# A change to a kernel

A Trainium2 kernel in Tile for eight cores. Each change is traced through the code before it is run; then its result is given, and at the end why.

## The inputs

From the reference program:

~~~python
D_MODEL = 1024
BATCH = 1
SEQ = 512
DEPTH = 1
HEAD_DIM = 64
A_HEADS = 8
A_KV_HEADS = 2
A_WINDOW = 128
B_HEADS = 8
B_KV_GROUPS = 2
CMP_BLOCK = 32
CMP_STRIDE = 16
CMP_HIDDEN = 256
SLC_BLOCK = 64
SLC_TOPK = 16
NSA_WINDOW = 512
NUM_BUCKETS = 32
MAX_DISTANCE = 128
D_FF = 2816
CONV_WIDTH = 3
Q_BLOCK = 128
EPS = 1e-6
NEG = -1e30
BIG = 1e30
A_Q_DIM = A_HEADS * HEAD_DIM
A_KV_DIM = A_KV_HEADS * HEAD_DIM
B_Q_DIM = B_HEADS * HEAD_DIM
B_KV_DIM = B_KV_GROUPS * HEAD_DIM
B_GATE_DIM = 3 * B_HEADS
IN_SPLITS = (A_Q_DIM, A_KV_DIM, A_KV_DIM, B_Q_DIM, B_KV_DIM, B_KV_DIM, B_KV_DIM, B_KV_DIM, B_KV_DIM, B_KV_DIM, B_GATE_DIM, D_MODEL, D_MODEL)
IN_DIM = sum(IN_SPLITS)
IN_OFFSETS = tuple(int(o) for o in np.cumsum(IN_SPLITS)[:-1])
kernel_name = 'hybrid_swa_nsa_convffn'
_drawn_inputs = setup_float32
def setup_float32(seed: int = 0) -> dict:
    key = jax.random.key(0)
    ks = jax.random.split(key, 20)
    f32 = jnp.float32
    def nrm(k, shape, scale):
        return jax.random.normal(k, shape, f32) * scale
    L, D = DEPTH, D_MODEL
    cmp_in = CMP_BLOCK * HEAD_DIM
    return {
        'x': nrm(ks[0], (BATCH, SEQ, D), 1.0),
        'norm_mix': 1.0 + nrm(ks[1], (L, D), 0.02),
        'w_in': nrm(ks[2], (L, D, IN_DIM), D ** -0.5),
        'attn_sinks': nrm(ks[3], (L, A_HEADS), 0.5),
        'cmp_pos_k': nrm(ks[4], (L, CMP_BLOCK, HEAD_DIM), 0.1),
        'cmp_w1_k': nrm(ks[5], (L, cmp_in, CMP_HIDDEN), cmp_in ** -0.5),
        'cmp_w2_k': nrm(ks[6], (L, CMP_HIDDEN, HEAD_DIM), CMP_HIDDEN ** -0.5),
        'cmp_pos_v': nrm(ks[7], (L, CMP_BLOCK, HEAD_DIM), 0.1),
        'cmp_w1_v': nrm(ks[8], (L, cmp_in, CMP_HIDDEN), cmp_in ** -0.5),
        'cmp_w2_v': nrm(ks[9], (L, CMP_HIDDEN, HEAD_DIM), CMP_HIDDEN ** -0.5),
        'w_up_a': nrm(ks[10], (L, A_Q_DIM, D), A_Q_DIM ** -0.5),
        'w_up_b': nrm(ks[11], (L, B_Q_DIM, D), B_Q_DIM ** -0.5),
        'w_out': nrm(ks[12], (L, D, D), D ** -0.5),
        'norm_ffn': 1.0 + nrm(ks[13], (L, D), 0.02),
        'w_ffn_in': nrm(ks[14], (L, D, 2 * D_FF), D ** -0.5),
        'conv_w': nrm(ks[15], (L, CONV_WIDTH, 2 * D_FF), CONV_WIDTH ** -0.5),
        'conv_b': nrm(ks[16], (L, 2 * D_FF), 0.01),
        'w_ffn_out': nrm(ks[17], (L, D_FF, D), D_FF ** -0.5),
        'rel_bias_table': nrm(ks[18], (NUM_BUCKETS, A_HEADS + B_HEADS), 0.5),
        'norm_final': 1.0 + nrm(ks[19], (D,), 0.02),
    }
def setup_float32(seed=0):
    import zlib
    import numpy as np
    out = dict(_drawn_inputs(seed))
    spreads = {}
    factors = {'norm_mix': 8.0,
     'attn_sinks': 51.86,
     'cmp_pos_k': 8.0,
     'cmp_pos_v': 10.525,
     'norm_ffn': 3.65,
     'conv_b': 7.658,
     'norm_final': 8.065}
    for name, (base, spread) in spreads.items():
        noise = np.random.default_rng([zlib.crc32(name.encode()), seed]).standard_normal(out[name].shape)
        drawn = base * np.exp(spread * noise) if base else spread * noise
        out[name] = __import__('jax').numpy.asarray(drawn.astype(out[name].dtype))
    for name, factor in factors.items():
        out[name] = (out[name] * factor).astype(out[name].dtype)
    return out
def setup_inputs():
    return {k: jnp.asarray(v).astype(jnp.bfloat16) for k, v in setup_float32(0).items()}
~~~

## The kernel

This version passes the check below. Parts that the changes do not touch are left out, as marked.

~~~python
import dataclasses
import math
import numpy as np
import ml_dtypes
from concourse import bass, mybir
AF = mybir.ActivationFunctionType
ALU = mybir.AluOpType
AX = mybir.AxisListType
BF = mybir.dt.bfloat16
F32 = mybir.dt.float32
HF = mybir.dt.float16
I32 = mybir.dt.int32
# ... lines 13 to 21 left out
def _constants():
    bf = ml_dtypes.bfloat16
    eye = np.eye(128, dtype=np.float32)
    anti = eye[::-1].copy()
    anti31 = np.zeros((128, 32), np.float32)
# ... lines 27 to 29 left out
    sel8 = (p[:, None] == p[None, :] % 8).astype(np.float32)
    cb = np.concatenate([eye, anti, anti31, sel8], axis=1).astype(bf)
    c64 = (p[:, None] % 64 == p[None, :] % 64).astype(np.float32) / 1024
    c8 = (p[:, None] // 8 == p[None, :] // 8).astype(np.float32) / 1024
    rows = (p >= 31).astype(np.float32)[:, None]
    cf = np.concatenate([c64, c8, rows], axis=1).astype(np.float32)
    oh = np.zeros((33, 2048), np.float32)
# ... lines 37 to 52 left out
        call = getattr(self._engine, name)
        def pinned(*args, **kwargs):
            return self._tc.keep_in_program_order(call(*args, **kwargs))
        return pinned
def kernel(tc, ins, outs):
    nc = tc.nc
    cb_np, cf_np, oh_np = _constants()
    cb_d = nc.inline_tensor(cb_np, "const_cb")
    cf_d = nc.inline_tensor(cf_np, "const_cf")
# ... lines 62 to 70 stand in the diff
    w_in = ins["w_in"][0].rearrange("(k p) n -> p k n", p=128)
    with (
        tc.sbuf_pool(name="c", bufs=1) as cp,
        tc.sbuf_pool(name="w", bufs=2) as wp,
        tc.sbuf_pool(name="w4", bufs=4) as wp4,
        tc.psum_pool(name="mm", bufs=4) as pmm,
        tc.psum_pool(name="pt", bufs=2) as ppt,
        tc.psum_pool(name="py", bufs=1) as ppy,
        tc.psum_pool(name="sm", bufs=1) as psm,
    ):
        every1 = cp.tile([128, 8, 512], HF, name="every1")
        gall = cp.tile([128, 8, 128], BF, name="gall")
        hidall = cp.tile([128, 8, 32], HF, name="hidall")
        yall = cp.tile([128, 8, 64], BF, name="yall")
        h2all = [cp.tile([128, 8, 8, 32], BF, name=f"h2all{h}") for h in range(2)]
        rsall = [cp.tile([128, 8, 128], BF, name=f"rsall{r}") for r in range(4)]
        ogall = [cp.tile([128, 8, 128], BF, name=f"ogall{r}") for r in range(4)]
        shared = [every1[:], gall[:], hidall[:], yall[:]] + [t[:] for t in h2all + rsall + ogall]
        zero = cp.tile([128, 512], BF, name="zero")
        DVE.memset(zero[:], 0.0)
# ... lines 91 to 135 stand in the diff
        gcol = cp.tile([128, 16], F32, name="gcol")
        identf = cp.tile([128, 128], F32, name="identf")
        ident16 = cp.tile([128, 128], HF, name="ident16")
        rbc = cp.tile([128, 512], F32, name="rbc")
        psr = psm.tile([128, 512], F32, name="sm")
        DVE.tensor_copy(identf[:], ident)
        DVE.tensor_copy(ident16[:], ident)
        def spread_rstd(t):
            PE.matmul(psr[:, 128 * t:128 * t + 128], lhsT=rstd[:, t:t + 1].to_broadcast([128, 128]), rhs=identf[:], start=True, stop=True)
        def gcols(o):
            ps = ppt.tile([128, 1024], BF, name="pst")
            PE.transpose(ps[:, 0:8], par[:, o // 8, :], ident[0:8, 0:8])
            DVE.tensor_copy(gcol[:, o:o + 8], ps[:, 0:8])
        for t in range(4):
            junk = wp.tile([128, 1024], BF, name="junk")
            ACT.activation(junk[:], xt[t][:], AF.Square, accum_out=ssq[:, t:t + 1])
            POOL.tensor_scalar(rstd[:, t:t + 1], ssq[:, t:t + 1], 1.0 / 1024, EPS, ALU.mult, ALU.add)
            POOL.tensor_tensor(rstd[:, t:t + 1], rstd[:, t:t + 1], half[:], ALU.pow)
            ps = ppt.tile([128, 1024], BF, name="pst")
            for k in range(8):
                PE.transpose(ps[:, 128 * k:128 * k + 128], xt[t][:, 128 * k:128 * k + 128], ident)
            DVE.tensor_copy(hT[:, :, 128 * t:128 * t + 128], ps[:].rearrange("p (k t) -> p k t", k=8))
            if t == 1:
                gcols(0)
# ... lines 160 to 167 stand in the diff
            for k in range(8):
                PE.matmul(psk[:], lhsT=wkvg[:, k, :], rhs=hT[:, k, :], start=k == 0, stop=k == 7)
                if k in (1, 3):
                    spread_rstd(2 + k // 2)
            ACT.copy(rbc[:], psr[:])
            mykv = cp.tile([128, 512], HF, name="mykv")
# ... lines 174 to 202 stand in the diff
            wfi = cp.tile([128, 8, 704], BF, name="wfi")
            wfo = cp.tile([128, 3, 1024], BF, name="wfo")
            cf = cp.tile([128, 257], F32, name="cf")
            c64, c8, rowmask = cf[:, 0:128], cf[:, 128:256], cf[:, 256:257]
            cw = cp.tile([4, 704], BF, name="cw")
            nf8 = cp.tile([8, 128], BF, name="nf8")
            xown = cp.tile([128, 512], BF, name="xown")
            wo = ins["w_out"][0].rearrange("(k p) n -> p k n", p=128)
            wf = ins["w_ffn_in"][0].rearrange("(k p) n -> p k n", p=128)
# ... lines 212 to 222 stand in the diff
            base = scr[:, :]
            def over(offset, ap):
                return bass.AP(tensor=base.tensor, offset=offset, ap=ap)
            SP.dma_start(out=biasA[:, 0:256], in_=over(640, [[1, 128], [1, 256]]))
            with nc.allow_non_contiguous_dma(reason="sink column"):
# ... lines 228 to 241 stand in the diff
            DVE.tensor_copy(posT[:], ps[:, 0:32])
            psh = [pmm.tile([128, 512], F32, name="ps") for _ in range(2)]
            hb = cp.tile([128, 1], F32, name="hb")
            for p in range(32):
                for i in range(2):
                    sl = slice(64 * i, 64 * i + 64)
                    PE.matmul(psh[i][sl, 32:33], lhsT=w1[sl, p, :], rhs=posT[sl, p:p + 1], start=p == 0, stop=p == 31)
# ... lines 249 to 288 stand in the diff
                n = 4 * len(slots)
                for i in range(n):
# ... lines 291 to 296 stand in the diff
            yps = ppy.tile([128, 512], F32, name="py")
            st = {}
            def stage_s(b, qt):
                q = slice(128 * qt, 128 * qt + 128)
                sps = pmm.tile([128, 512], F32, name="ps")
                if b == 0:
                    k0 = max(qt - 1, 0)
                    nb = qt + 1 - k0
                    n = 128 * nb + 1
                    PE.matmul(sps[:, n - 1:n], lhsT=anti, rhs=biasA[:, 256:257], start=True, stop=True)
                    PE.matmul(sps[:, 0:n - 1], lhsT=anti, rhs=biasA[:, 257 - n:256], start=True, stop=False)
                    rows, slot = slice(0, 64), 0
                else:
                    k0 = 0
                    nb = qt + 1
                    n = 128 * nb
                    PE.matmul(sps[:, 0:n], lhsT=anti, rhs=biasB[:, 512 - n:512], start=True, stop=False)
                    rows, slot = slice(64, 128), 1 + b
                PE.matmul(sps[:, 0:128 * nb], lhsT=qT[rows, q], rhs=kv[rows, slot, 128 * k0:128 * (k0 + nb)], start=False, stop=True)
                DVE.tensor_reduce(nmax[:, b, qt:qt + 1], sps[:, 0:n], axis=AX.X, op=ALU.max, negate=True)
                pr = wp4.tile([128, 512], HF, name="pr")
                ACT.activation(pr[:, 0:n], sps[:, 0:n], AF.Exp, bias=nmax[:, b, qt:qt + 1], accum_out=sums[:, b, qt:qt + 1])
                st[b, qt] = (k0, nb, pr)
            def scaled_ident(b, qt):
                dg = wp4.tile([128, 128], HF, name="dg")
                if b < 3:
                    DVE.reciprocal(rs[:, b, qt:qt + 1], sums[:, b, qt:qt + 1])
                if b == 0:
# ... lines 325 to 331 stand in the diff
                dg = st[b, qt, "d"]
                pst = ppt.tile([128, 512], F32, name="pst")
# ... lines 334 to 340 stand in the diff
                st[b, qt] = (k0, nb, prT)
            def stage_v(b, qt):
                k0, nb, prT = st[b, qt]
                o = yps[0:64, 128 * qt:128 * qt + 128] if b == 0 else yps[64:128, 128 * qt:128 * qt + 128]
                for i in range(nb):
                    PE.matmul(o, lhsT=V[:, 4 * b + k0 + i, :], rhs=prT[:, 128 * i:128 * i + 128],
                              start=i == 0 and (b == 0 or (b, qt) == (2, 0)), stop=i == nb - 1 and (b == 0 or (b, qt) == (1, 3)))
# ... lines 348 to 361 stand in the diff
            vc = cp.tile([32, 64], HF, name="vc")
            lcs = cp.tile([128, 4, 31], F32, name="lcs")
            pc = cp.tile([128, 4, 31], HF, name="pc")
# ... lines 365 to 371 stand in the diff
                psv = pmm.tile([128, 512], F32, name="ps")
                for jj in range(4):
                    PE.matmul(psv[0:31, 0:64], lhsT=hsel[64:128, jj, 0:31], rhs=w2[64:128, jj, :], start=jj == 0, stop=jj == 3)
                ACT.mul(vc[0:31, :], psv[0:31, 0:64], 0.5)
            def cmp_s():
                psx = pmm.tile([128, 512], F32, name="ps")
                for qt in range(4):
                    q = slice(128 * qt, 128 * qt + 128)
                    PE.matmul(psx[:, 32 * qt:32 * qt + 31], lhsT=biasC[:, q], rhs=anti31[0:31, 0:31], start=True, stop=False)
                    PE.matmul(psx[:, 32 * qt:32 * qt + 31], lhsT=qT[64:128, q], rhs=kc[64:128, 0:31], start=False, stop=True)
                lc = psx[:, 0:128].rearrange("p (t c) -> p t c", c=32)[:, :, 0:31]
                DVE.tensor_reduce(nmax[:, 3, :], lc, axis=AX.X, op=ALU.max, negate=True)
                DVE.tensor_tensor(lcs[:], lc, nmax[:, 3, :].unsqueeze(2).to_broadcast([128, 4, 31]), ALU.add)
                ACT.activation(pc[:], lcs[:], AF.Exp)
            def cmp_d():
                DVE.tensor_reduce(sums[:, 3, :], pc[:], axis=AX.X, op=ALU.add)
                DVE.reciprocal(rs[:, 3, :], sums[:, 3, :])
                for qt in range(4):
                    scaled_ident(3, qt)
            def cmp_t():
                pst = ppt.tile([128, 512], F32, name="pst")
                for qt in range(4):
                    PE.matmul(pst[0:31, 128 * qt:128 * qt + 128], lhsT=pc[:, qt, :], rhs=st[3, qt, "d"][:], start=True, stop=True)
                ACT.copy(pcT[0:31, :], pst[0:31, :])
# ... lines 396 to 413 stand in the diff
            cc.wait_inc(S[1], inc, acquire=[gall[:]])
            dummy2 = cp.tile([128, 1], F32, name="dummy2")
            def keep_warm(n):
                psw = psm.tile([128, 512], F32, name="sm")
                for _ in range(n):
                    PE.matmul(psw[:, 0:256], lhsT=zero[:, 0:128], rhs=zero[:, 0:256], start=True, stop=True)
            yT = cp.tile([128, 512], BF, name="yT")
            DVE.tensor_copy(yT[:, 0:256], yps[:, 0:256])
            ACT.copy(yT[:, 256:512], yps[:, 256:512])
            inc = cc.remote_dma_broadcast_einops(
                yall[:], yT[:], remote_sem=S[3], rearrange="R p (H S f) -> S p R (H f)", sizes={"f": 32, "H": 2})
            cc.wait_inc(S[3], inc, acquire=[yall[:]])
            hold(wout[0:1, 2, 0:1], yT[0:1, 0:1])
            SP.dma_start(out=wout[:, 2:5, :], in_=wo[:, 2:5, :])
            SP.dma_start(out=wout[:, 5:8, :], in_=wo[:, 5:8, :])
            SP.dma_start(out=wfi[:, :, 0:352], in_=wf[:, :, ds(352 * pid, 352)])
            SP.dma_start(out=wfi[:, :, 352:704], in_=wf[:, :, ds(2816 + 352 * pid, 352)])
            ACT.activation(dummy2[:], yT[:, 511:512], AF.Silu)
            ps = ppt.tile([128, 1024], BF, name="pst")
            cts = [(0, 128), (128, 128), (256, 96), (352, 128), (480, 128), (608, 96)]
            ccol = cp.tile([128, 6, 4], F32, name="ccol")
            DVE.memset(ccol[:], 0.0)
            for i, (o, n) in enumerate(cts):
                PE.transpose(ps[0:n, 4 * i:4 * i + 4], cw[:, o:o + n], ident[0:4, 0:4])
            for i0 in (0, 3):
                DVE.tensor_copy(ccol[:, i0:i0 + 2, :], ps[:, 4 * i0:4 * i0 + 8].rearrange("p (a b) -> p a b", b=4))
                DVE.tensor_copy(ccol[0:96, i0 + 2, :], ps[0:96, 4 * i0 + 8:4 * i0 + 12])
            psf = psm.tile([128, 512], F32, name="sm")
# ... lines 442 to 448 stand in the diff
            po = ppy.tile([128, 512], F32, name="py")
            for ch in range(2):
                cs = slice(4 * ch, 4 * ch + 4)
                pu = [pmm.tile([128, 512], F32, name="ps") for _ in range(2)]
                for c in range(4 * ch, 4 * ch + 4):
                    for r in range(8):
                        for a in range(2):
                            sl = slice(64 * a, 64 * a + 64)
                            PE.matmul(pu[a][:, 64 * (c % 4):64 * (c % 4) + 64], lhsT=wup[sl, r, 128 * c:128 * c + 128], rhs=yall[sl, r, :], start=r == 0, stop=r == 7)
                for a, m in ((0, ma), (1, mb)):
                    DVE.scalar_tensor_tensor(m[:, cs], gall[:, cs, 64 * a:64 * a + 64], 1.0, pu[a][:, 0:256].rearrange("p (c t) -> p c t", c=4), ALU.add, ALU.mult)
                DVE.tensor_tensor(mt[:, cs], ma[:, cs], mb[:, cs], ALU.add)
            for k in range(8):
                for hf in range(2):
                    PE.matmul(po[64 * hf:64 * hf + 64, :], lhsT=mt[:, k, :], rhs=wout[:, k, 512 * hf:512 * hf + 512], start=k == 0, stop=k == 7)
            x2 = cp.tile([128, 512], F32, name="x2")
            DVE.scalar_tensor_tensor(x2[:], po[:], 0.5, xown[:], ALU.mult, ALU.add)
            def row_rstd(src, cmat, name):
                junk = wp.tile([128, 1024], BF, name="junk")
# ... lines 468 to 474 stand in the diff
                s3 = cp.tile([128, 1], F32, name=name + "c")
                POOL.tensor_tensor(s3[:], s2[:], half[:], ALU.pow)
                return s3
            keep_warm(8)
            r2 = row_rstd(x2[:], c64, "n2")
            keep_warm(6)
            h2 = cp.tile([128, 512], BF, name="h2")
            DVE.tensor_scalar(h2[:], x2[:], r2[:], None, ALU.mult)
            pst = ppt.tile([128, 1024], BF, name="pst")
            for c in range(4):
                PE.transpose(pst[:, 128 * c:128 * c + 128], h2[:, 128 * c:128 * c + 128], ident)
            v = pst[:, 0:512].rearrange("p (c h H f) -> p h H c f", c=4, h=2, H=2)
            for H in range(2):
                h2s = cp.tile([128, 8, 32], BF, name=f"h2s{H}")
                for h in range(2):
                    DVE.tensor_tensor(h2s[:, 4 * h:4 * h + 4, :], v[:, h, H],
                                      gcol[:, 8 + 4 * h:12 + 4 * h].unsqueeze(2).to_broadcast([128, 4, 32]), ALU.mult)
                inc = cc.remote_dma_broadcast_einops(h2all[H][:], h2s[:], remote_sem=S[4 + H], repeat="R p k f -> S p R k f")
                cc.wait_inc(S[4 + H], inc, acquire=[h2all[H][:]])
            keep_warm(20)
            hold(wfo[0:1, 0, 0:1], h2s[0:1, 0, 0:1])
            SP.dma_start(out=wfo[:, 0:2, :], in_=wfod[0:256, :].rearrange("(c p) n -> p c n", p=128))
            SP.dma_start(out=wfo[0:96, 2, :], in_=wfod[256:352, :])
            for hf in range(2):
                SP.dma_start(out=xscr[:, 512 * hf:512 * hf + 512], in_=x2[64 * hf:64 * hf + 64, :])
            x2r = cp.tile([128, 4, 128], F32, name="x2r")
            xb = xscr[:, :]
            SP.dma_start(out=x2r[:], in_=bass.AP(tensor=xb.tensor, offset=0, ap=[[128, 128], [16384, 4], [1, 128]]))
# ... lines 503 to 570 stand in the diff
~~~

## The check

Each version is built for the chip and then run in the instruction-level simulator with its race detector on. The run must end, and the outputs must be finite and agree with the reference within bounds. A version can fail by a data race, a semaphore race, a deadlock, NaN or inf, wrong values, a read of memory that it has not written, or a refusal by the build. The simulator fills memory that was never written with NaN and refuses most reads of bytes that still belong to an earlier tile. Tile gives a tile its slot at its first write; tiles of one tag take their slots in the order in which the code first writes them, while other ready work may be reordered; a deadlock over slots is found when the kernel is built. The race detector takes semaphore waits and drains, with what follows from them, as order. Queue order serves between TensorE's matmuls and transposes, except in the row-tile case below; on another engine it does not order a compute instruction's write after an earlier compute instruction's read, whatever the distance. It also counts as data races, when nothing orders them, two engines on one PSUM bank and 32-partition quadrant, reads included; two matmuls from different row tiles of one tiling mode into one bank and quadrant; and two Pool instructions in which different Q7 cores both read or both write the same 16 partitions, the cores being counted from each operand's start partition. A wait on an engine's compute instruction covers its earlier compute instructions. Most reads of SBUF or PSUM bytes last written under another tensor's name are refused, padding included.

## Change 1, to the kernel above

~~~diff
--- before.py
+++ after.py
@@ -62,9 +62,6 @@
     oh_d = nc.inline_tensor(oh_np, "const_oh")
     scr = nc.dram_tensor("scr_bias", [2, 2048], BF)
     xscr = nc.dram_tensor("scr_x2", [64, 1024], F32)
-    pid = nc.partition_id()
-    g = pid // 4
-    j = pid % 4
     ds = bass.ds
     ACT, DVE, PE, SP, POOL = (_InOrder(tc, e) for e in (nc.scalar, nc.vector, nc.tensor, nc.sync, nc.gpsimd))
     x = ins["x"][0]
@@ -91,45 +88,45 @@
         psw = psm.tile([128, 512], F32, name="sm")
         for i in range(8):
             PE.matmul(psw[:], lhsT=zero[:, 0:128], rhs=zero[:], start=True, stop=True)
+        cb = cp.tile([128, 416], BF, name="cb")
+        SP.dma_start(out=cb[:, 0:128], in_=cb_d[:, 0:128])
+        ident, anti, anti31, sel8 = cb[:, 0:128], cb[:, 128:256], cb[:, 256:288], cb[:, 288:416]
+        xt = [cp.tile([128, 1024], BF, name=f"xt{t}") for t in range(4)]
+        for t in range(4):
+            SP.dma_start(out=xt[t][:], in_=x[128 * t:128 * t + 128, :])
+        par = cp.tile([8, 2, 128], BF, name="par")
+        ACT.dma_start(out=par[:, 0, :], in_=ins["norm_mix"][0].rearrange("(k p) -> k p", p=128))
         dummy = cp.tile([128, 2], F32, name="dummy")
         DVE.memset(dummy[:], 0.0)
         tab = cp.tile([33, 2], BF, name="tab")
         DVE.memset(tab[32:33, :], NEGV)
-        cb = cp.tile([128, 416], BF, name="cb")
-        SP.dma_start(out=cb[:, 0:128], in_=cb_d[:, 0:128])
-        ident, anti, anti31, sel8 = cb[:, 0:128], cb[:, 128:256], cb[:, 256:288], cb[:, 288:416]
-        xt = [cp.tile([128, 1024], BF, name=f"xt{t}") for t in range(4)]
-        par = cp.tile([8, 2, 128], BF, name="par")
-        ACT.dma_start(out=par[:, 0, :], in_=ins["norm_mix"][0].rearrange("(k p) -> k p", p=128))
-        for t in range(4):
-            (ACT if t == 2 else SP).dma_start(out=xt[t][:], in_=x[128 * t:128 * t + 128, :])
+        ACT.activation(dummy[:, 1:2], dummy[:, 0:1], AF.Exp)
+        half = cp.tile([128, 1], F32, name="half")
+        POOL.memset(half[:], -0.5)
+        pid = nc.partition_id()
+        g = pid // 4
+        j = pid % 4
         off = 512 + 64 * g + 256 * j + 512 * ((j + 3) // 4)
         swap = 128 * (j // 2)
         wkv = cp.tile([128, 8, 128], BF, name="wkv")
         SP.dma_start(out=wkv[:, :, 0:64], in_=w_in[:, :, ds(off + swap, 64)])
         SP.dma_start(out=wkv[:, :, 64:128], in_=w_in[:, :, ds(off + 128 - swap, 64)])
-        with nc.allow_non_contiguous_dma(reason="bias columns"):
-            ACT.dma_start(out=tab[0:32, :].unsqueeze(2), in_=ins["rel_bias_table"].rearrange("r (a c) -> r a c", a=2)[:, :, ds(pid, 1)])
-        ACT.activation(dummy[:, 1:2], dummy[:, 0:1], AF.Exp)
         wq = cp.tile([128, 8, 128], BF, name="wq")
         SP.dma_start(out=wq[:, :, 0:64], in_=w_in[:, :, ds(64 * pid, 64)])
         SP.dma_start(out=wq[:, :, 64:128], in_=w_in[:, :, ds(768 + 64 * pid, 64)])
+        with nc.allow_non_contiguous_dma(reason="bias columns"):
+            SP.dma_start(out=tab[0:32, :].unsqueeze(2), in_=ins["rel_bias_table"].rearrange("r (a c) -> r a c", a=2)[:, :, ds(pid, 1)])
+        oh = cp.tile([33, 2048], BF, name="oh")
+        SP.dma_start(out=oh[:], in_=oh_d[:, :])
+        pos = cp.tile([32, 128], BF, name="pos")
+        SP.dma_start(out=pos[:, 0:64], in_=ins["cmp_pos_k"][0])
+        SP.dma_start(out=pos[:, 64:128], in_=ins["cmp_pos_v"][0])
         w1 = cp.tile([128, 32, 64], BF, name="w1")
         w2 = cp.tile([128, 4, 64], BF, name="w2")
         for i, s in enumerate("kv"):
             sl = slice(64 * i, 64 * i + 64)
             SP.dma_start(out=w1[sl], in_=ins["cmp_w1_" + s][0].rearrange("(p d) h -> d p h", d=64)[:, :, ds(64 * j, 64)])
-        oh = cp.tile([33, 2048], BF, name="oh")
-        SP.dma_start(out=oh[:], in_=oh_d[:, :])
-        wg = cp.tile([128, 8, 4], BF, name="wg")
-        SP.dma_start(out=wg[:, :, 0:3], in_=w_in[:, :, ds(2048 + 3 * pid, 3)])
-        pos = cp.tile([32, 128], BF, name="pos")
-        SP.dma_start(out=pos[:, 0:64], in_=ins["cmp_pos_k"][0])
-        SP.dma_start(out=pos[:, 64:128], in_=ins["cmp_pos_v"][0])
         SP.dma_start(out=cb[:, 128:416], in_=cb_d[:, 128:416])
-        SP.dma_start(out=par[:, 1, :], in_=ins["norm_ffn"][0].rearrange("(k p) -> k p", p=128))
-        half = cp.tile([128, 1], F32, name="half")
-        POOL.memset(half[:], -0.5)
         ssq = cp.tile([128, 4], F32, name="ssq")
         rstd = cp.tile([128, 4], F32, name="rstd")
         hT = cp.tile([128, 8, 512], BF, name="hT")
@@ -160,8 +157,15 @@
             if t >= 2:
                 spread_rstd(t - 2)
         wkvg = cp.tile([128, 8, 128], HF, name="wkvg")
-        for k in range(8):
-            DVE.tensor_scalar(wkvg[:, k, :], wkv[:, k, :], gcol[:, k:k + 1], None, ALU.mult)
+        wqg = cp.tile([128, 8, 128], HF, name="wqg")
+        for wo_, w in ((wkvg, wkv), (wqg, wq)):
+            for k in range(8):
+                DVE.tensor_scalar(wo_[:, k, :], w[:, k, :], gcol[:, k:k + 1], None, ALU.mult)
+        hTg = cp.tile([128, 8, 512], BF, name="hTg")
+        def scale_rows(k):
+            POOL.tensor_scalar(hTg[:, k, :], hT[:, k, :], gcol[:, k:k + 1], None, ALU.mult)
+        for k in range(3):
+            scale_rows(k)
         with tc.collective(replica_groups=[list(range(8))], shared_outs=shared, sems=14) as cc:
             S = cc.sems
             psk = pmm.tile([128, 512], F32, name="ps")
@@ -174,29 +178,25 @@
             DVE.tensor_tensor(mykv[:], psk[:], rbc[:], ALU.mult)
             inc = cc.remote_dma_broadcast_einops(every1[:], mykv[:], remote_sem=S[0], repeat="R p f -> S p R f")
             cc.wait_inc(S[0], inc, acquire=[every1[:]])
-            wqg = cp.tile([128, 8, 128], HF, name="wqg")
-            for k in range(8):
-                DVE.tensor_scalar(wqg[:, k, :], wq[:, k, :], gcol[:, k:k + 1], None, ALU.mult)
+            for k in range(3, 8):
+                scale_rows(k)
+            psb = pmm.tile([128, 512], F32, name="ps")
+            for i in range(16):
+                PE.matmul(psb[:, 0:32].rearrange("p (h i) -> p i h", h=2)[:, i, :], lhsT=oh[:, 128 * i:128 * i + 128], rhs=tab[:], start=True, stop=True)
+            brT = cp.tile([128, 32], BF, name="brT")
+            DVE.tensor_copy(brT[:], psb[:, 0:32])
             psq = pmm.tile([128, 512], F32, name="ps")
-            for k in range(8):
-                PE.matmul(psq[:], lhsT=wqg[:, k, :], rhs=hT[:, k, :], start=k == 0, stop=k == 7)
-            DVE.tensor_tensor(wg[:, :, 0:3], wg[:, :, 0:3], gcol[:, 0:8].unsqueeze(2).to_broadcast([128, 8, 3]), ALU.mult)
+            for k in range(4):
+                PE.matmul(psq[:], lhsT=wqg[:, k, :], rhs=hT[:, k, :], start=k == 0, stop=False)
+            ps = ppt.tile([128, 1024], BF, name="pst")
+            PE.transpose(ps[0:32, 0:128], brT[:], ident)
+            brow = cp.tile([32, 128], BF, name="brow")
+            DVE.tensor_copy(brow[:], ps[0:32, 0:128])
+            for k in range(4, 8):
+                PE.matmul(psq[:], lhsT=wqg[:, k, :], rhs=hT[:, k, :], start=False, stop=k == 7)
             qT = cp.tile([128, 512], HF, name="qT")
             DVE.scalar_tensor_tensor(qT[:], psq[:], 0.125, rbc[:], ALU.mult, ALU.mult)
-            brow = cp.tile([2, 2048], BF, name="brow")
-            for i in range(4):
-                psb = pmm.tile([128, 512], F32, name="ps")
-                PE.matmul(psb[0:2, :], lhsT=tab[:], rhs=oh[:, 512 * i:512 * i + 512], start=True, stop=True)
-                ACT.copy(brow[:, 512 * i:512 * i + 512], psb[0:2, :])
-            psn = psm.tile([128, 512], F32, name="sm")
-            for t in range(4):
-                for k in range(8):
-                    PE.matmul(psn[:, 4 * t:4 * t + 3], lhsT=hT[:, k, 128 * t:128 * t + 128], rhs=wg[:, k, 0:3], start=k == 0, stop=k == 7)
-            gate = cp.tile([128, 4, 3], F32, name="gate")
-            DVE.tensor_tensor(gate[:], psn[:, 0:16].rearrange("p (t c) -> p t c", c=4)[:, :, 0:3],
-                              rstd[:].unsqueeze(2).to_broadcast([128, 4, 3]), ALU.mult)
-            ACT.activation(gate[:], gate[:], AF.Tanh, scale=0.5)
-            DVE.tensor_scalar(gate[:], gate[:], 0.5, 0.5, ALU.mult, ALU.add)
+            wg = cp.tile([128, 8, 4], BF, name="wg")
             wgab = cp.tile([128, 8, 256], BF, name="wgab")
             wup = cp.tile([128, 8, 1024], BF, name="wup")
             wout = cp.tile([128, 8, 1024], BF, name="wout")
@@ -212,11 +212,9 @@
             wfod = ins["w_ffn_out"][0]
             def hold(dst, src):
                 DVE.tensor_copy(dst, src)
-            SP.dma_start(out=scr[:, :], in_=brow[:])
-            hold(wgab[0:1, 0, 0:1], qT[0:1, 0:1])
-            hold(wgab[0:1, 0, 128:129], qT[0:1, 0:1])
-            SP.dma_start(out=wgab[:, :, 0:128], in_=w_in[:, :, ds(2072 + 128 * pid, 128)])
-            SP.dma_start(out=wgab[:, :, 128:256], in_=w_in[:, :, ds(3096 + 128 * pid, 128)])
+            SP.dma_start(out=scr[:, :].rearrange("h (i p) -> (h i) p", p=128), in_=brow[:])
+            hold(wg[0:1, 0, 0:1], mykv[0:1, 0:1])
+            SP.dma_start(out=wg[:, :, 0:3], in_=w_in[:, :, ds(2048 + 3 * pid, 3)])
             biasB = cp.tile([128, 512], BF, name="biasB")
             biasA = cp.tile([128, 257], BF, name="biasA")
             biasC = cp.tile([31, 512], BF, name="biasC")
@@ -228,14 +226,16 @@
                 SP.dma_start(out=biasA[:, 256:257], in_=ins["attn_sinks"][0:1, ds(pid, 1)].to_broadcast([128, 1]))
             SP.dma_start(out=biasB[:], in_=over(2048, [[1, 128], [1, 512]]))
             SP.dma_start(out=biasC[:], in_=over(2048 + 1024, [[16, 31], [1, 512]]))
-            SP.dma_start(out=cf[:], in_=cf_d[:, :])
             for i, s in enumerate("kv"):
                 sl = slice(64 * i, 64 * i + 64)
                 SP.dma_start(out=w2[sl], in_=ins["cmp_w2_" + s][0].rearrange("(j h) d -> h j d", h=64))
+            SP.dma_start(out=wgab[:, :, 0:128], in_=w_in[:, :, ds(2072 + 128 * pid, 128)])
+            SP.dma_start(out=wgab[:, :, 128:256], in_=w_in[:, :, ds(3096 + 128 * pid, 128)])
+            SP.dma_start(out=cf[:], in_=cf_d[:, :])
+            SP.dma_start(out=par[:, 1, :], in_=ins["norm_ffn"][0].rearrange("(k p) -> k p", p=128))
             wua = ins["w_up_a"][0].rearrange("(r d) n -> d r n", d=64)
             wub = ins["w_up_b"][0].rearrange("(r d) n -> d r n", d=64)
             SP.dma_start(out=wup[0:64, 0:4], in_=wua[:, 0:4])
-            gcols(8)
             ps = ppt.tile([128, 1024], BF, name="pst")
             PE.transpose(ps[:, 0:32], pos[:], ident[0:32, 0:32])
             posT = cp.tile([128, 32], BF, name="posT")
@@ -249,40 +249,11 @@
             for i in range(2):
                 sl = slice(64 * i, 64 * i + 64)
                 DVE.tensor_copy(hb[sl, :], psh[i][sl, 32:33])
+            psw = psm.tile([128, 512], F32, name="sm")
+            for _ in range(6):
+                PE.matmul(psw[:], lhsT=zero[:, 0:128], rhs=zero[:], start=True, stop=True)
             kv = cp.tile([128, 4, 512], HF, name="kv")
             DVE.tensor_copy(kv[:], every1[:, ds(4 * g, 4), :])
-            psh = [pmm.tile([128, 512], F32, name="ps") for _ in range(2)]
-            for p in range(32):
-                for i in range(2):
-                    sl = slice(64 * i, 64 * i + 64)
-                    k1 = kv[sl, 1, p:p + 1]
-                    win = dataclasses.replace(k1, ap=[list(k1.ap[0]), [16, 31]])
-                    PE.matmul(psh[i][sl, 0:31], lhsT=w1[sl, p, :], rhs=win, start=p == 0, stop=p == 31)
-            hx = cp.tile([128, 32], F32, name="hx")
-            DVE.memset(hx[:, 31:32], 0.0)
-            for i in range(2):
-                sl = slice(64 * i, 64 * i + 64)
-                DVE.tensor_scalar(hx[sl, 0:31], psh[i][sl, 0:31], hb[sl, :], None, ALU.add)
-            hy = cp.tile([128, 32], F32, name="hy")
-            DVE.tensor_tensor(hy[:], hx[:], hx[:], ALU.mult)
-            DVE.tensor_scalar(hy[:], hy[:], 0.044715, 1.0, ALU.mult, ALU.add)
-            DVE.tensor_tensor(hy[:], hy[:], hx[:], ALU.mult)
-            ACT.activation(hy[:], hy[:], AF.Tanh, scale=math.sqrt(2 / math.pi))
-            hid = cp.tile([128, 32], HF, name="hid")
-            DVE.scalar_tensor_tensor(hid[:], hy[:], 1.0, hx[:], ALU.add, ALU.mult)
-            inc = cc.remote_dma_broadcast_einops(hidall[:], hid[:], remote_sem=S[2], repeat="R p f -> S p R f")
-            cc.wait_inc(S[2], inc, acquire=[hidall[:]])
-            hold(wup[0:1, 4, 0:1], hid[0:1, 0:1])
-            POOL.tensor_tensor(wgab[:], wgab[:], gcol[:, 0:8].unsqueeze(2).to_broadcast([128, 8, 256]), ALU.mult)
-            SP.dma_start(out=wup[0:64, 4:8], in_=wua[:, 4:8])
-            SP.dma_start(out=wup[64:128], in_=wub)
-            SP.dma_start(out=cw[0:3, :].rearrange("p (u c) -> p u c", u=2), in_=ins["conv_w"][0].rearrange("p (u c) -> p u c", u=2)[:, :, ds(352 * pid, 352)])
-            SP.dma_start(out=cw[3:4, :].rearrange("p (u c) -> p u c", u=2), in_=ins["conv_b"][0:1].rearrange("p (u c) -> p u c", u=2)[:, :, ds(352 * pid, 352)])
-            SP.dma_start(out=nf8[:], in_=ins["norm_final"].rearrange("(k p) -> k p", p=128))
-            for hf in range(2):
-                for H in range(2):
-                    SP.dma_start(out=xown[64 * hf + 32 * H:64 * hf + 32 * H + 32, :], in_=x[ds(256 * H + 32 * pid, 32), 512 * hf:512 * hf + 512])
-            SP.dma_start(out=wout[:, 0:2, :], in_=wo[:, 0:2, :])
             V = cp.tile([128, 12, 64], HF, name="V")
             for sl, slots, b0 in ((slice(64, 128), (0,), 0), (slice(0, 64), (2, 3), 4)):
                 ps = ppt.tile([128, 1024], HF, name="pst")
@@ -291,6 +262,24 @@
                     t = i % 4
                     PE.transpose(ps[:, 64 * i:64 * i + 64], kv[sl, slots[i // 4], 128 * t:128 * t + 128], ident16[sl, sl])
                 ACT.copy(V[:, b0:b0 + n, :], ps[:, 0:64 * n].rearrange("p (a d) -> p a d", d=64))
+            psh = [pmm.tile([128, 512], F32, name="ps") for _ in range(2)]
+            for p in range(32):
+                for i in range(2):
+                    sl = slice(64 * i, 64 * i + 64)
+                    k1 = kv[sl, 1, p:p + 1]
+                    win = dataclasses.replace(k1, ap=[list(k1.ap[0]), [16, 31]])
+                    PE.matmul(psh[i][sl, 0:31], lhsT=w1[sl, p, :], rhs=win, start=p == 0, stop=p == 31)
+            psn = pmm.tile([128, 512], F32, name="ps")
+            for t in range(4):
+                for k in range(8):
+                    PE.matmul(psn[:, 4 * t:4 * t + 3], lhsT=hTg[:, k, 128 * t:128 * t + 128], rhs=wg[:, k, 0:3], start=k == 0, stop=k == 7)
+            gate = cp.tile([128, 4, 3], F32, name="gate")
+            def nsa_gates():
+                DVE.tensor_tensor(gate[:], psn[:, 0:16].rearrange("p (t c) -> p t c", c=4)[:, :, 0:3],
+                                  rstd[:].unsqueeze(2).to_broadcast([128, 4, 3]), ALU.mult)
+                ACT.activation(gate[:], gate[:], AF.Tanh, scale=0.5)
+                DVE.tensor_scalar(gate[:], gate[:], 0.5, 0.5, ALU.mult, ALU.add)
+                DVE.tensor_tensor(gate[:, 0, 0:1], gate[:, 0, 0:1], rowmask, ALU.mult)
             nmax = cp.tile([128, 4, 4], F32, name="nmax")
             sums = cp.tile([128, 4, 4], F32, name="sums")
             rs = cp.tile([128, 4, 4], F32, name="rs")
@@ -325,7 +314,7 @@
                     DVE.tensor_scalar(dg[:], ident16[:], rs[:, 0, qt:qt + 1], None, ALU.mult)
                 else:
                     gi = b % 3
-                    DVE.tensor_scalar(dg[:], ident16[:], rs[:, b, qt:qt + 1], gate[:, qt, gi:gi + 1], ALU.mult, ALU.mult)
+                    POOL.tensor_scalar(dg[:], ident16[:], rs[:, b, qt:qt + 1], gate[:, qt, gi:gi + 1], ALU.mult, ALU.mult)
                 st[b, qt, "d"] = dg
             def stage_t(b, qt):
                 k0, nb, pr = st[b, qt]
@@ -334,7 +323,7 @@
                 for i in range(nb):
                     PE.matmul(pst[:, 128 * i:128 * i + 128], lhsT=pr[:, 128 * i:128 * i + 128], rhs=dg[:], start=True, stop=True)
                 prT = wp4.tile([128, 512], HF, name="prT")
-                if nb != 2:
+                if qt % 2:
                     ACT.copy(prT[:, 0:128 * nb], pst[:, 0:128 * nb])
                 else:
                     DVE.tensor_copy(prT[:, 0:128 * nb], pst[:, 0:128 * nb])
@@ -348,14 +337,44 @@
             order = [(0, qt) for qt in range(4)]
             for qt in range(4):
                 order += [(2, qt), (1, qt)]
+            hx = cp.tile([128, 32], F32, name="hx")
+            DVE.memset(hx[:, 31:32], 0.0)
+            for i in range(2):
+                sl = slice(64 * i, 64 * i + 64)
+                DVE.tensor_scalar(hx[sl, 0:31], psh[i][sl, 0:31], hb[sl, :], None, ALU.add)
+            hy = cp.tile([128, 32], F32, name="hy")
+            hid = cp.tile([128, 32], HF, name="hid")
+            DVE.tensor_tensor(hy[:], hx[:], hx[:], ALU.mult)
+            DVE.tensor_scalar(hy[:], hy[:], 0.044715, 1.0, ALU.mult, ALU.add)
+            DVE.tensor_tensor(hy[:], hy[:], hx[:], ALU.mult)
+            ACT.activation(hy[:], hy[:], AF.Tanh, scale=math.sqrt(2 / math.pi))
+            stage_s(*order[0])
+            DVE.scalar_tensor_tensor(hid[:], hy[:], 1.0, hx[:], ALU.add, ALU.mult)
+            inc = cc.remote_dma_broadcast_einops(hidall[:], hid[:], remote_sem=S[2], repeat="R p f -> S p R f")
+            cc.wait_inc(S[2], inc, acquire=[hidall[:]])
+            hold(wup[0:1, 4, 0:1], hid[0:1, 0:1])
+            SP.dma_start(out=wup[0:64, 4:8], in_=wua[:, 4:8])
+            SP.dma_start(out=wup[64:128], in_=wub)
+            SP.dma_start(out=cw[0:3, :].rearrange("p (u c) -> p u c", u=2), in_=ins["conv_w"][0].rearrange("p (u c) -> p u c", u=2)[:, :, ds(352 * pid, 352)])
+            SP.dma_start(out=cw[3:4, :].rearrange("p (u c) -> p u c", u=2), in_=ins["conv_b"][0:1].rearrange("p (u c) -> p u c", u=2)[:, :, ds(352 * pid, 352)])
+            SP.dma_start(out=nf8[:], in_=ins["norm_final"].rearrange("(k p) -> k p", p=128))
+            for hf in range(2):
+                for H in range(2):
+                    SP.dma_start(out=xown[64 * hf + 32 * H:64 * hf + 32 * H + 32, :], in_=x[ds(256 * H + 32 * pid, 32), 512 * hf:512 * hf + 512])
+            SP.dma_start(out=wout[:, 0:2, :], in_=wo[:, 0:2, :])
+            stage_s(*order[1])
+            nsa_gates()
             gmine = cp.tile([128, 2, 512], BF, name="gmine")
-            DVE.tensor_tensor(gate[:, 0, 0:1], gate[:, 0, 0:1], rowmask, ALU.mult)
-            def project_gate(a):
-                psg = psm.tile([128, 512], F32, name="sm")
-                for k in range(8):
-                    PE.matmul(psg[:], lhsT=wgab[:, k, 128 * a:128 * a + 128], rhs=hT[:, k, :], start=k == 0, stop=k == 7)
+            gst = {}
+            def project_gate(n):
+                a, k0 = divmod(n, 4)
+                if k0 == 0:
+                    gst[a] = psm.tile([128, 512], F32, name="sm")
+                for k in (2 * k0, 2 * k0 + 1):
+                    PE.matmul(gst[a][:], lhsT=wgab[:, k, 128 * a:128 * a + 128], rhs=hTg[:, k, :], start=k == 0, stop=k == 7)
+            def finish_gate(a):
                 gt = wp.tile([128, 512], F32, name="gt")
-                DVE.tensor_tensor(gt[:], psg[:], rbc[:], ALU.mult)
+                DVE.tensor_tensor(gt[:], gst[a][:], rbc[:], ALU.mult)
                 ACT.activation(gmine[:, a, :], gt[:], AF.Tanh, scale=0.5)
             hsel = cp.tile([128, 4, 32], HF, name="hsel")
             kc = cp.tile([128, 32], HF, name="kc")
@@ -365,7 +384,7 @@
             pcT = cp.tile([32, 512], HF, name="pcT")
             def cmp_kv():
                 DVE.tensor_copy(hsel[:], hidall[:, ds(4 * g, 4), :])
-                psc = psm.tile([128, 512], F32, name="sm")
+                psc = pmm.tile([128, 512], F32, name="ps")
                 for jj in range(4):
                     PE.matmul(psc[64:128, 0:31], lhsT=w2[0:64, jj, :], rhs=hsel[0:64, jj, 0:31], start=jj == 0, stop=jj == 3)
                 ACT.mul(kc[64:128, 0:31], psc[64:128, 0:31], 0.5)
@@ -396,18 +415,24 @@
             def cmp_v():
                 for qt in range(4):
                     PE.matmul(yps[64:128, 128 * qt:128 * qt + 128], lhsT=vc[0:31, :], rhs=pcT[0:31, 128 * qt:128 * qt + 128], start=False, stop=False)
-            extra = {6: cmp_kv, 7: lambda: project_gate(0), 8: cmp_s, 9: cmp_d, 10: cmp_t, 11: cmp_v, 12: lambda: project_gate(1)}
+            extra = {5: cmp_kv, 6: cmp_s, 7: cmp_d, 8: cmp_t, 9: cmp_v}
             for i in range(len(order) + 3):
-                if i < len(order):
+                if 2 <= i < len(order):
                     stage_s(*order[i])
                 if 0 <= i - 1 < len(order):
                     scaled_ident(*order[i - 1])
+                if 3 <= i < 11:
+                    project_gate(i - 3)
                 if 0 <= i - 2 < len(order):
                     stage_t(*order[i - 2])
                 if 0 <= i - 3 < len(order):
                     stage_v(*order[i - 3])
                 if i in extra:
                     extra[i]()
+                if i in (7, 11):
+                    finish_gate(i // 8)
+                if i == 10:
+                    gcols(8)
             inc = cc.remote_dma_broadcast_einops(
                 gall[:], gmine[:].rearrange("p a t -> p (a t)"), remote_sem=S[1],
                 rearrange="R p (q S f) -> S p R (q f)", sizes={"f": 32, "q": 4})
@@ -442,7 +467,7 @@
             PE.matmul(psf[:, 0:128], lhsT=sel8[0:8, :], rhs=nf8[:], start=True, stop=True)
             gfin = cp.tile([128, 128], F32, name="gfin")
             DVE.tensor_copy(gfin[:], psf[:, 0:128])
-            keep_warm(16)
+            keep_warm(6)
             mt = cp.tile([128, 8, 64], BF, name="mt")
             ma = wp.tile([128, 512], F32, name="gt")[:].rearrange("p (c t) -> p c t", c=8)
             mb = wp.tile([128, 512], F32, name="gt")[:].rearrange("p (c t) -> p c t", c=8)
@@ -468,7 +493,7 @@
                 n = src.shape[-1]
                 s1 = cp.tile([128, 1], F32, name=name + "a")
                 ACT.activation(junk[:, 0:n], src, AF.Square, accum_out=s1[:])
-                pn = psm.tile([128, 512], F32, name="sm")
+                pn = ppy.tile([128, 512], F32, name="py")
                 PE.matmul(pn[:, 0:1], lhsT=cmat, rhs=s1[:], start=True, stop=True)
                 s2 = cp.tile([128, 1], F32, name=name + "b")
                 DVE.tensor_scalar(s2[:], pn[:, 0:1], EPS, None, ALU.add)
@@ -503,68 +528,87 @@
             ug = cp.tile([128, 6, 514], BF, name="ug")
             DVE.memset(ug[:, :, 0:2], 0.0)
             z = cp.tile([128, 3, 2, 2, 128], BF, name="z")
-            def ffn_in(H, c):
-                cv = []
+            cs = {}
+            def unit_in(H, c):
                 for u in range(2):
                     i = 3 * u + c
                     o, n = cts[i]
                     pf = pmm.tile([128, 512], F32, name="ps")
                     for k in range(8):
                         PE.matmul(pf[0:n, 0:256], lhsT=wfi[:, k, o:o + n], rhs=h2all[H][:, :, k, :], start=k == 0, stop=k == 7)
-                    if u:
-                        ACT.copy(ug[0:n, i, 2 + 256 * H:258 + 256 * H], pf[0:n, 0:256])
-                    else:
-                        DVE.tensor_copy(ug[0:n, i, 2 + 256 * H:258 + 256 * H], pf[0:n, 0:256])
+                    ACT.copy(ug[0:n, i, 2 + 256 * H:258 + 256 * H], pf[0:n, 0:256])
                     c0 = wp.tile([128, 256], F32, name=f"c0{u}")
                     ACT.activation(c0[0:n], pf[0:n, 0:256], AF.Identity, scale=ccol[0:n, i, 2:3], bias=ccol[0:n, i, 3:4])
                     DVE.scalar_tensor_tensor(c0[0:n], ug[0:n, i, 1 + 256 * H:257 + 256 * H], ccol[0:n, i, 1:2], c0[0:n], ALU.mult, ALU.add)
                     c1 = wp.tile([128, 256], F32, name=f"c1{u}")
                     DVE.scalar_tensor_tensor(c1[0:n], ug[0:n, i, 256 * H:256 + 256 * H], ccol[0:n, i, 0:1], c0[0:n], ALU.mult, ALU.add)
-                    cv.append(c1)
+                    cs[H, c, u] = c1
+            def unit_z(H, c):
+                n = cts[c][1]
                 sg = wp.tile([128, 256], F32, name="sg")
-                ACT.activation(sg[0:n], cv[1][0:n], AF.Silu)
+                ACT.activation(sg[0:n], cs[H, c, 1][0:n], AF.Silu)
                 DVE.tensor_tensor(z[0:n, c, H].rearrange("p t (s f) -> p s t f", s=8),
-                                  cv[0][0:n].rearrange("p (s t f) -> p s t f", s=8, t=2),
+                                  cs[H, c, 0][0:n].rearrange("p (s t f) -> p s t f", s=8, t=2),
                                   sg[0:n].rearrange("p (s t f) -> p s t f", s=8, t=2), ALU.mult)
-            def ffn_out(r):
+            po_ = {}
+            def out_mm(r, cc_):
                 H, tt = r // 2, r % 2
+                for hf in range(2):
+                    if 0 in cc_:
+                        po_[r, hf] = ppt.tile([128, 512], F32, name="pst") if r == 3 else pmm.tile([128, 512], F32, name="ps")
+                    for c in cc_:
+                        n = cts[c][1]
+                        PE.matmul(po_[r, hf][:], lhsT=z[0:n, c, H, tt, :], rhs=wfo[0:n, c, 512 * hf:512 * hf + 512], start=c == 0, stop=c == 2)
+            def out_send(r):
                 fo = wp.tile([128, 1024], BF, name="fo")
-                for hf in range(2):
-                    pf = pmm.tile([128, 512], F32, name="ps")
-                    for c in range(3):
-                        n = cts[c][1]
-                        PE.matmul(pf[:], lhsT=z[0:n, c, H, tt, :], rhs=wfo[0:n, c, 512 * hf:512 * hf + 512], start=c == 0, stop=c == 2)
-                    if hf:
-                        ACT.copy(fo[:, 512:1024], pf[:])
-                    else:
-                        DVE.tensor_copy(fo[:, 0:512], pf[:])
+                DVE.tensor_copy(fo[:, 0:512], po_[r, 0][:])
+                ACT.copy(fo[:, 512:1024], po_[r, 1][:])
                 inc = cc.remote_dma_broadcast_einops(
                     rsall[r][:], fo[:], remote_sem=S[6 + r], rearrange="R (S f) (ch c) -> S (f ch) R c", sizes={"ch": 8, "S": 8})
                 cc.wait_inc(S[6 + r], inc, acquire=[rsall[r][:]])
-            def finish(r):
-                red = ppt.tile([128, 512], F32, name="pst")
+            x3 = {}
+            def fin_a(r):
+                red = psm.tile([128, 512], F32, name="sm")
                 for R in range(8):
                     PE.matmul(red[:, 0:128], lhsT=ident, rhs=rsall[r][:, R, :], start=R == 0, stop=R == 7)
-                x3 = wp.tile([128, 128], F32, name="x3")
-                DVE.tensor_tensor(x3[:], red[:, 0:128], x2r[:, r, :], ALU.add)
-                s3 = row_rstd(x3[:], c8, f"f{r}")
+                x3[r] = cp.tile([128, 128], F32, name=f"x3{r}")
+                DVE.tensor_tensor(x3[r][:], red[:, 0:128], x2r[:, r, :], ALU.add)
+            def fin_b(r):
+                s3 = row_rstd(x3[r][:], c8, f"f{r}")
                 og = wp.tile([128, 128], BF, name="og")
-                DVE.scalar_tensor_tensor(og[:], x3[:], s3[:], gfin[:], ALU.mult, ALU.mult)
+                DVE.scalar_tensor_tensor(og[:], x3[r][:], s3[:], gfin[:], ALU.mult, ALU.mult)
                 inc = cc.remote_dma_broadcast_einops(ogall[r][:], og[:], remote_sem=S[10 + r], repeat="R p c -> S p R c")
                 cc.wait_inc(S[10 + r], inc, acquire=[ogall[r][:]])
                 H, tt = r // 2, r % 2
                 dst = outs[0][0].rearrange("(H s t f) d -> H t s (f d)", H=2, s=8, t=2)[H, tt].rearrange("s (p c) -> p s c", c=128)
                 SP.dma_start(out=dst, in_=ogall[r][:])
-            for c in range(3):
-                ffn_in(0, c)
-            ffn_in(1, 0)
-            ffn_out(0)
-            ffn_out(1)
-            ffn_in(1, 1)
-            ffn_in(1, 2)
-            finish(0)
-            ffn_out(2)
-            ffn_out(3)
-            finish(1)
-            finish(2)
-            finish(3)
+            unit_in(0, 0)
+            unit_in(0, 1)
+            unit_z(0, 0)
+            unit_in(0, 2)
+            unit_z(0, 1)
+            unit_in(1, 0)
+            unit_z(0, 2)
+            out_mm(0, (0, 1, 2))
+            out_send(0)
+            unit_in(1, 1)
+            unit_z(1, 0)
+            out_mm(1, (0, 1, 2))
+            out_send(1)
+            unit_in(1, 2)
+            unit_z(1, 1)
+            out_mm(2, (0, 1))
+            out_mm(3, (0, 1))
+            unit_z(1, 2)
+            fin_a(0)
+            out_mm(2, (2,))
+            out_send(2)
+            fin_b(0)
+            out_mm(3, (2,))
+            out_send(3)
+            fin_a(1)
+            fin_b(1)
+            fin_a(2)
+            fin_b(2)
+            fin_a(3)
+            fin_b(3)
~~~

### Trace

1. Hunks in order.
   - Hunk 1: `pid`, `g`, `j` leave the head of the kernel.
   - Hunk 2: loads reordered. `half` moves up, `tab` and `oh` go to SP, the `wg` and `par[:, 1]` loads leave.
   - Hunk 3: `wqg` is built earlier. A new `hTg` (8x512 BF) is written by POOL in `scale_rows`.
   - Hunk 4: the bias row becomes 16 matmuls into `psb[:, 0:32]`, then `brT`, a transpose and `brow` [32, 128]. The gate matmuls leave.
   - Hunks 5-6: the `scr` store is reshaped. `wg`, `wgab`, `cf` and `par[:, 1]` load later, and `gcols(8)` leaves.
   - Hunks 7-8: six warm matmuls on tag `sm`. `V` comes before the window matmuls, and `psn` goes to tag `ps`.
   - Hunks 9-10: POOL writes `dg` for b > 0. The `prT` copy goes by `qt % 2`.
   - Hunk 11: the `hid` chain moves after `order`. `project_gate(n)` is split into 8 parts with `gst[a]` on tag `sm`, and `finish_gate` is new.
   - Hunks 12-13: `psc` goes to tag `ps`. The pipeline loop gets a new schedule.
   - Hunks 14-16: fewer warm matmuls, `pn` on tag `py`, and the FFN tail reordered with `red` on `sm` and `po_` on `ps`/`pst`.

2. Hunks 1-2. Is `pid` used before it exists? Its first uses are `g` and `j`, then `off` and `ds(...)`, all after `pid = nc.partition_id()`. `half` is written by POOL before its first read in the `rstd` power. `tab[32:33]` is memset and `tab[0:32]` loaded, both before the `psb` matmuls. These close.

3. Hunk 3. `POOL.tensor_scalar(hTg[:, k, :], hT[:, k, :], gcol[:, k:k + 1], None, ALU.mult)` has SBUF operands only, so the PSUM ban on GpSimd is not met. All operands start at partition 0, so each core keeps its own 16 partitions. k = 0..2 run before the collective and 3..7 after the first wait, so all 8 blocks exist before `psn` reads them. `wgab` is no longer scaled by `gcol`, but its partner is now `hTg`, so the scaling is applied once.

4. Hunk 4. Matmul i writes columns i and 16+i of `psb`, rows p, with the value bias(h, 128i+p). The transpose puts row 16h+i in `brow`. The store `"h (i p) -> (h i) p"` sends row 16h+i to `scr[h, 128i:128i+128]`. For i=0, 7 and 15 with h=1 the rows are 16, 23 and 31, which agree. Each `start=True` matmul may clear the bank's bits, but nothing accumulates there; the Trainium skill's PSUM page says that only bits, not data, are cleared. `psq` is a different tile, so its k=0..3 partial sum survives the transpose into `pst`. Closed.

5. Hunks 5-8. `wg` gets `hold` from `mykv`, then the DMA writes columns 0:3, which is all that `psn` reads. `rowmask` lies in `cf`, loaded by SP before `nsa_gates` reads it. Tag `ps` has 4 slots: two `psh`, `psn`, and `sps` of `stage_s(*order[0])`. The `psh` pair is released by the two `hx` operations, which come before the second `sps`. No slot is asked for too early here.

6. Hunks 9-10. `dg` by POOL reads `ident16`, `rs` and `gate`, all SBUF. `nsa_gates()` stands before the loop, so `gate` is written first. The `prT` copy is ACT for odd `qt` and DVE for even `qt`. This split matters in step 8.

7. Hunks 11 and 13, tag `sm`. `tc.psum_pool(name="sm", bufs=1)` has one slot. `order` is (0,0) (0,1) (0,2) (0,3) (2,0) (1,0) (2,1) (1,1) (2,2) (1,2) (2,3) (1,3), 12 entries, and the loop runs i = 0..14.
   - i=3: n=0, a=0, k0=0. `gst[0]` takes the slot after the warm tile, which no later line uses. k=0 and 1 are run.
   - i=4, 5, 6: n=1, 2, 3 run k=2..7, and the group stops at k=7. No reader yet.
   - i=7: n=4, `divmod(4, 4)` is (1, 0), so `gst[1] = psm.tile(...)`, and its first matmul is issued by `project_gate(4)`.
   - In the same trip `finish_gate(0)` (7 // 8 = 0) reads `gst[0]`, but it stands at the end of the trip, after `stage_t`, `stage_v` and `extra[7]`.
   Question: can the slot be freed before the matmul that needs it? It is freed only once all accessors of `gst[0]` are done, the last being `DVE.tensor_tensor(gt[:], gst[a][:], rbc[:], ALU.mult)` of `finish_gate(0)`.

8. Could DVE run that read while PE waits? PE and DVE are `_InOrder` wrappers, whose calls go through `keep_in_program_order`, so neither may reorder its own instructions. The DVE work of trip 7 before `finish_gate(0)` is:
   - `stage_s(*order[7])`: its matmuls come before `project_gate(4)` on PE, so its reduce can run.
   - `scaled_ident(*order[6])`, (2,1): the reciprocal can run.
   - `stage_t(*order[5])`, which is (1,0). `qt % 2` is 0, so the copy is `DVE.tensor_copy(prT[:, 0:128 * nb], pst[:, 0:128 * nb])`. It reads the `pst` matmuls of this `stage_t`, issued on PE after `project_gate(4)`.
   - `cmp_d` and its reciprocal, after that copy.
   So the cycle is: PE's `gst[1]` matmul waits for the slot; the slot waits for the DVE read of `gst[0]`; that read stands behind the DVE copy of `prT`; the copy waits for `stage_t` matmuls behind the `gst[1]` matmul.

9. Is there a way out? A second slot: the pools hold 4+2+1+1 = 8 banks, all that PSUM has per partition, and `sm` is given one. A different tag: both `gst` tiles have `name="sm"`. An earlier finish: `if i in (7, 11)` is the only call. No line within `stage_t` can move its matmuls ahead of `project_gate`, which is called before it. The cycle stays closed, and depends on no timing.

10. The second turn, at i=10 and 11: `finish_gate(1)` comes after n=7, and the next `sm` tile is `keep_warm`'s or `psf`, later in the code. Only the handover from `gst[0]` to `gst[1]` is wrong.

11. Hunk 12: `psc` on `ps` is read by ACT before its slot is asked for again, and `yps` keeps `py` until `yT` has been copied. In hunk 15 `pn` takes `py` after the `x2` operation has read `po`. `po` itself is a new `py` tile after `yps`. No cycle.

12. Tail. `out_mm(2, (0, 1))` holds two `ps` tiles and `out_mm(3, (0, 1))` two `pst` tiles. `unit_in` is complete by then, and `fin_a(0)` uses `sm` while `fin_b(0)` uses `py`. `out_mm(2, (2,))` follows with `z` of (1, 2) written. `cs[H, c, u]` with two slots per `c1{u}` name: `unit_in(0, 2)` reuses the slot of c=0 after `unit_z(0, 0)` read it. No fault.

13. Space: `hTg` adds 8192 bytes per partition and `brow` falls from 4096 to 256. The full total is not formed here.

14. Weighing. The single-slot `sm` handover in trip 7 is a certain cycle on in-order queues and is met when slots are assigned. Nothing else found would fail before it. The forecast is a deadlock over the slot, most likely reported by the build.

Verdict before the run: it deadlocks (chance of passing: 4 in 100).

### Result

The version deadlocked.

~~~text
concourse.bass_interp.DeadlockException: Deadlock detected!
Tile sm_736 (needed by I-737, InstMatmult from kernel.py::55) is waiting for a slot of tag 'sm' (without tag= or offset=, a tile's tag is its name) of pool 'sm' (bufs=1); all of that tag's slots are held by sm_640.
If the tiles on a line above must be live at the same time, raise bufs= for their tag or give some of them another tag.
Core 0, ins I-738, InstMatmult from kernel.py::55 deadlocked waiting for instruction I-737, InstMatmult from kernel.py::55 to start in instruction I-738
Core 0, ins I-740, InstMatmult from kernel.py::55 deadlocked waiting for instruction I-738, InstMatmult from kernel.py::55 to start in instruction I-740
Core 0, ins I-751, InstTensorScalarPtr from kernel.py::55 deadlocked waiting for instruction I-745, Inst
~~~

## Trying a fix

Step 8 found this fault: the message's sm_736, needed by I-737, matches gst[1], and its holder sm_640 matches gst[0]. The repair must put the DVE read in finish_gate(0) before trip 7; gst[0] stops in trip 6, so calling it there keeps one bank. The message is cut.

~~~diff
--- before.py
+++ after.py
@@ -430,5 +430,5 @@
                 if i in extra:
                     extra[i]()
-                if i in (7, 11):
+                if i in (6, 11):
                     finish_gate(i // 8)
                 if i == 10:
~~~

At the end of trip 6 every PE result ahead of the read comes from trip 6 or earlier, so gst[0] is released before project_gate(4); 6 // 8 is 0 and 11 // 8 stays 1. The four dg tiles of cmp_d need slots from stage_t in trip 8, but PE reaches it and cmp_t without the next dg. A race or deadlock in the new tail could have been hidden, since the build stopped earlier; none is found in the printed lines. Chance of passing: 77 in 100.

The patched version passed the check.

The passing run confirms that reading `gst[0]` in trip 6 removes the slot cycle, and the patch cures the fault; the patched version was not run on a chip. It gives up only the wait of that read until the end of trip 7. "The four dg tiles of cmp_d need slots from stage_t in trip 8" is wrong: only the fourth does, as three slots are free after trip 7's `stage_t`. Nor must the read come before trip 7: within that trip it need only stand ahead of the DVE copy of `prT` in `stage_t`. No run tested the other hunks alone.

## Why change 1 failed

The rule is in the code: with `bufs=1` and calls pinned by `keep_in_program_order`, a tile's last reader must not stand, in its engine's order, behind work that waits for the next tile's first write or for an instruction queued behind that write. Before the change, `project_gate(a)` filled `psg` and issued its read within one call, so nothing could come between them.

On a chip. The build stops while the instructions are being ordered, so no program exists and nothing reaches a chip.

The trace in hindsight. The forecast was right, and steps 7 and 8 decided it.

One item of step 1 is wrong: `oh` was already loaded by SP, so only `tab`, and `xt[2]`, which step 1 does not name, moved from ACT to SP. The forecast does not rest on it.

Step 9's conclusion about `stage_t` needs only the call order; the bank sum 4+2+1+1 = 8 holds. Step 13 did not form the total. The passing run settles the doubts about the other hunks for the check, since the patched version differs from the failing one only in the trip of `finish_gate(0)`. Step 14's "reported by the build" agrees with the slot message. The trace named no second fault.

To carry over. When a single-slot PSUM tile is split into parts spread over a software-pipelined loop, check that nothing ahead of its last reader, on that reader's in-order engine, waits for the next tile's first write or for work queued behind that write.
